# A change to a kernel

A Trainium2 kernel in raw Bass. Each change is traced through the code before it is run; then its result is given, and at the end why.

## The inputs

From the reference program:

~~~python
D_MODEL = 1024
BATCH = 1
SEQ = 1024
DEPTH = 1
DEC_BATCH = 8
DEC_SEQ = 8
PAST_LEN = 1024
PAGE_SIZE = 128
N_BRANCH = 3
BRANCH_W = 512
CONV_W = BRANCH_W
CONV_K = 31
HG_HEADS = 4
HG_DK = 128
HG_DV = 128
HG_CHUNK = 64
ATT_HEADS = 8
ATT_HD = 64
Q_BLOCK = 128
PEER_HEADS = 8
N_KEYS = 128
N_EXPERTS = N_KEYS * N_KEYS
PEER_DK = 256
PEER_TOPK = 16
PEER_BLOCK = 128
FORGET_BIAS_INIT = 3.0
EPS = 1e-6
GATE_FLOOR = 1e-20
MASK_VALUE = -1e30
IN_SIZES = (2 * CONV_W, HG_HEADS * HG_DK, HG_HEADS * HG_DK, HG_HEADS * HG_DV, HG_HEADS * HG_DV,
            ATT_HEADS * ATT_HD, ATT_HEADS * ATT_HD, ATT_HEADS * ATT_HD, ATT_HEADS, N_BRANCH * D_MODEL)
IN_COLS = sum(IN_SIZES)
kernel_name = 'hybrid_conv_hgrn2_fox_peer_step'
~~~

The reference program's inputs, by name, type and shape:

~~~text
x_prompt: float32 [1, 1024, 1024]
x_sample: float32 [8, 8, 1024]
cache_k: float32 [1, 80, 128, 8, 64]
cache_v: float32 [1, 80, 128, 8, 64]
cache_logf: float32 [1, 80, 128, 8]
state_conv: float32 [1, 8, 30, 512]
state_hgrn: float32 [1, 8, 4, 128, 128]
page_table: int32 [8, 8]
norm1_g: float32 [1, 1024]
w_in: float32 [1, 1024, 7688]
conv_dw: float32 [1, 31, 512]
conv_db: float32 [1, 512]
conv_ln_g: float32 [1, 512]
conv_ln_b: float32 [1, 512]
hg_lb_logits: float32 [1, 512]
hg_norm_g: float32 [1, 128]
att_fb: float32 [1, 8]
w_branch: float32 [1, 3, 512, 1024]
w_out: float32 [1, 1024, 1024]
norm2_g: float32 [1, 1024]
peer_wq: float32 [1, 1024, 2048]
peer_keys: float32 [1, 8, 2, 128, 128]
peer_u: float32 [1, 16384, 1024]
peer_v: float32 [1, 16384, 1024]
final_g: float32 [1024]
~~~

## The kernel

This version passes the check below. Parts that the changes do not touch are left out, as marked.

~~~python
from contextlib import ExitStack
import numpy as np
import concourse.bass as bass
from concourse import mybir
F32, I32, U32 = mybir.dt.float32, mybir.dt.int32, mybir.dt.uint32
ALU, ACT, AX = mybir.AluOpType, mybir.ActivationFunctionType, mybir.AxisListType
P = 128
D = 1024
KD = D // P
SEQ, DB, DT = 1024, 8, 8
NS = DB * DT
T = SEQ + NS
NT = 9
# ... lines 14 to 24 left out
def after(n):
    return n + 1
# ... lines 27 to 34 left out
    def __init__(self, nc, ctx, psum=None):
        self.nc, self.ctx, self.psum, self.banks, self.sems, self.start = nc, ctx, psum, 0, [], []
        ctx.callback(self.clear)
    def sb(self, name, shape, dt=F32):
        return self.ctx.enter_context(self.nc.sbuf_tensor(name, shape, dt))
    def bank(self, name, banks=1):
# ... lines 41 to 64 left out
def stage_norm(nc, io, keep):
    with ExitStack() as ctx:
# ... lines 67 to 72 left out
        consts, sumsq, std, recip, scaled, turned, stored = (
# ... lines 74 to 108 left out
        def _(pe):
            pe.wait_ge(consts, after(48))
            for t in range(NT):
                pe.wait_ge(scaled, after(t + 1))
                if t >= 4:
                    pe.wait_ge(stored, after(t - 3))
# ... lines 115 to 117 left out
def stage_hgrn(nc, io, keep):
    with ExitStack() as ctx:
# ... lines 120 to 129 left out
        at = [m.sb(f"h_at{u}", [P, P]) for u in range(2)]
# ... lines 131 to 156 left out
        def _(sp):
            sp.dma_start(reset[:, :], io["c_reset"].partition_broadcast(P)).then_inc(consts, 16)
            sp.dma_start(masks[:, :, :], io["c_levels"]).then_inc(consts, 16)
            sp.dma_start(batch[:, :], io["c_batch"]).then_inc(consts, 16)
            sp.dma_start(lb[:, 0, :], io["hg_lb"]).then_inc(consts, 16)
            sp.dma_start(gain[:, :], io["hg_norm"]).then_inc(consts, 16)
# ... lines 163 to 176 left out
        def _(pe):
            pe.wait_ge(pool_done, after(1))
            with pe.Fori(0, 4) as i:
# ... lines 180 to 198 left out
                def scores(t):
# ... lines 200 to 213 left out
                    pe.transpose(p_turn[0:n, 0:P], ke[:, cols], keep["ident"][:, :]).then_inc(turn, 1)
                scores(0)
                pe.wait_ge(v_ok, after(3 * i + 3))
                for t in range(NT):
                    n = P if t < NT - 1 else NS
                    if t < NT - 1:
# ... lines 220 to 229 left out
                        for c in range(2):
                            pe.wait_ge(st_ok, after(17 * i + 2 * t + c + 1))
                            pe.matmul(p_o[:, c * 64:c * 64 + 64], state[:, (2 * t + c) % 4, :], qe[:, t * P + c * 64:t * P + c * 64 + 64],
                                      start=False, stop=(c == 1), skip_group_check=True).then_inc((s0_used, o_ps)[c], 1)
# ... lines 234 to 253 left out
        def _(act):
            act.wait_ge(consts, after(80))
            with act.Fori(0, 4) as i:
                act.wait_ge(y_ok, after(i))
# ... lines 258 to 273 left out
                for c in range(3):
                    act.wait_ge(v_z, after(3 * i + c + 1))
                    if c < 2:
                        act.activation(v[:, 4 * c:4 * c + 4, :], pz[3 + c][:, :].rearrange("p (a n) -> p a n", a=4), ACT.Copy).then_inc(v_ok, 1)
                    else:
                        act.activation(v[0:NS, 8, :], pz[5][0:NS, 0:P], ACT.Copy).then_inc(v_ok, 1)
# ... lines 280 to 282 left out
                for t in range(NT):
# ... lines 284 to 287 left out
                    act.activation(keT[0:n, t % 2, :], p_turn[0:n, 0:P], ACT.Copy).then_inc(turned, 1)
                    act.wait_ge(o_ps, after(NT * i + t + 1))
                    act.activation(o[:, t * P:t * P + n], p_o[:, 0:n], ACT.Copy).then_inc(o_ok, 1)
# ... lines 291 to 297 left out
        def _(dve):
            lk = Link(dve, link)
            dve.wait_ge(consts, after(80))
# ... lines 301 to 309 left out
            with dve.Fori(0, 4) as i:
                dve.wait_ge(f_ok, after(3 * i + 3))
                dve.tensor_scalar(f[:, :], f[:, :], lb[:, 6, bass.ds(i, 1)], lb[:, 5, bass.ds(i, 1)], ALU.mult, ALU.add).then_inc(tmp_ok, 1)
                dve.wait_ge(tmp_ok, after(2 * i + 1))
                dve.tensor_scalar(lf[:, :], f[:, :], 1e-20, None, ALU.max).then_inc(fm_ok, 1)
                dve.tensor_scalar(k[:, :], f[:, :], -1.0, 1.0, ALU.mult, ALU.add).then_inc(k_ok, 1)
                dve.wait_ge(lf_ok, after(i + 1))
                dve.tensor_tensor_scan(b[:, :], reset[:, :], lf[:, :], 0.0, ALU.mult, ALU.add).then_inc(b_ok, 1)
# ... lines 318 to 342 left out
                def pick(t):
# ... lines 344 to 352 left out
                    dve.tensor_reduce(at[t % 2][0:n, 0:n], picked[0:n, first:, 0:n].rearrange("p l t -> p t l"), AX.X, ALU.add).then_inc(at_ok, 1)
                pick(0)
                for t in range(NT):
                    if t < NT - 1:
                        for c in range(2):
# ... lines 358 to 364 left out
                            dve.scalar_tensor_tensor(state[:, (2 * t + c + 1) % 4, :], state[:, (2 * t + c) % 4, :], decay[:, end:end + 1],
                                                     p_ds[c][:, 0:P], ALU.mult, ALU.add).then_inc(st_ok, 1)
                        pick(t + 1)
                    else:
                        dve.wait_ge(v_ok, after(3 * i + 3))
# ... lines 370 to 389 left out
                last.then_inc(y_ok, 1)
RING = 6
HEADS, TOPK = 8, 16
EXPERTS = HEADS * TOPK
# ... lines 394 to 408 left out
    def wait(self, back=0):
# ... lines 410 to 418 left out
class Plan:
    def __init__(self, g, start, conv, merge, tap, out, query):
        self.g, self.start, self.tap = g, start, tap
        self.tiles = [(j, 3 * g + j, P if 3 * g + j < 8 else NS) for j in range(3)]
# ... lines 423 to 425 left out
        self.units, self.at = [], start
# ... lines 427 to 446 left out
        self.at = max(self.at, self.one("L", 1).slot + 8)
# ... lines 448 to 464 left out
    def add(self, kind, n, step):
# ... lines 466 to 474 left out
        self.tiles = 3 if g < 2 else 2
# ... lines 476 to 500 left out
PLAN0, PLAN1 = Plan(0, START + 20, 10, 8, 20, 5, 4), Plan(1, FOX1.end, 4, 3, 12, 3, 3)
SAMPLE = PLAN1.end + 6
FOX2 = FoxPlan(2, SAMPLE + DB * BATCH + 14, 7, 3)
FOXES, PLANS = (FOX0, FOX1, FOX2), (PLAN0, PLAN1, Plan(2, FOX2.end, 4, 3, 11, 3, 2))
# ... lines 505 to 510 stand in the diff
    first = CHOOSE.get(t, 14)
    return slots_to(max(t - 1, 0)) + first + (at - 14) * (118 - first) // 104
def stage_experts(nc, io, keep):
    with ExitStack() as ctx:
        m = Place(nc, ctx, keep["psum"])
        ident, xT, branch, groups = keep["ident"], keep["xT"], keep["branch"], keep["groups"]
        ring = m.sb("p_ring", [P, RING, 2 * D])
# ... lines 518 to 530 stand in the diff
        tmp = m.sb("t_tmp", [P, 6 * GW])
        th, qT, s_ev = ([tmp[:, (2 * x + u) * GW:(2 * x + u + 1) * GW] for u in range(2)] for x in range(3))
        tails, taps, ln, mean_w = m.sb("c_tails", [P, 4, HALO]), m.sb("c_taps", [P, 4, CONV_K + 1]), m.sb("c_ln", [P, 2, 4]), m.sb("c_mean_w", [P, P])
        acc = [m.bank(f"p_acc{u}", 2) for u in range(2)]
# ... lines 535 to 537 left out
        scratch = [ring[:, :, :].rearrange("p r n -> p (r n)"), groups[0], groups[1]]
# ... lines 539 to 545 left out
        hT, hx = xT, groups[2][0:NS, 16 * 320:16 * 320 + D].rearrange("p (k n) -> p k n", k=KD)
# ... lines 547 to 556 left out
        lfc, c_all = tmp[0:64, 0:W], tmp[0:64, W:2 * W + NS]
        nmax, rsum, rinv = m.sb("g_nmax", [P, 1]), m.sb("g_rsum", [P, 1]), m.sb("g_rinv", [P, 1])
        sps = m.psum[:, 2048:2048 + W + NS]
        po, pt_new = m.psum[:, 3136:3264], m.psum[:, 3264:3392]
# ... lines 561 to 567 stand in the diff
        e1 = kbias = cand[:, :, :, :].rearrange("p a b c -> p (a b c)")[:, 0:T]
        lf = groups[2][:, 5120:5120 + T]
        def fox_parts(plan):
            g, n, keys = plan.g, plan.full, plan.off + plan.full
# ... lines 572 to 577 left out
            cuts = [flat[:, at + sum(sizes[:x]):at + sum(sizes[:x + 1])] for x in range(13)]
# ... lines 579 to 585 left out
        row_loaded = [m.sem(f"p_row_loaded{n}") for n in range(RING)]
        w_loaded = [m.sem(f"t_w_loaded{u}") for u in range(3)]
        (x_loaded, s_loaded, h_loaded, halo_loaded) = (m.sem("p_" + x + "_loaded") for x in "x s h halo".split())
        xnb_loaded = [m.sem(f"p_xnb_loaded{u}") for u in range(2)]
        k_loaded, v_loaded = [m.sem(f"g_k{u}_loaded") for u in range(2)], m.sem("g_v_loaded")
        lf_loaded = [m.sem(f"g_lf_loaded{n}") for n in range(PAGES)]
# ... lines 592 to 600 stand in the diff
        (mean_set, tanh_ok, glu_ok, c_link, tails_ps, tail_ok, mean_ps, cen_ok, sq_ok, var_ps, std_ok, rec_ok, nrm_ok, sw_ok) = (
            m.sem("c_" + x) for x in "mean_set tanh_ok glu_ok c_link tails_ps tail_ok mean_ps cen_ok sq_ok var_ps std_ok rec_ok nrm_ok sw_ok".split())
        (idx_tmp, lf_ok, zeroed, c_ok, cn_ok, bk_ok, bq0, bq_ok, qr_ok, sc_ps, max_ok, exp_ok, ri_ok, diag_ok, ta_ps, tb_ps, ta_ok, tb_ok, tn_ok,
         pv, o_ok) = (
            m.sem("g_" + x) for x in (
                "idx_tmp lf_ok zeroed c_ok cn_ok bk_ok bq0 bq_ok qr_ok sc_ps max_ok exp_ok ri_ok diag_ok ta_ps tb_ps ta_ok tb_ok tn_ok pv o_ok").split())
        fw_loaded = [m.sem(f"f_w{u}_loaded") for u in range(3)]
        (af_loaded, fk_loaded, fvl_loaded, fc_loaded) = (m.sem("f_" + x + "_loaded") for x in "af k v c".split())
        (f_consts, af_z, af_ok, e1_ok, lf_ok2, cs_ok, kbias_ok, lft, lft_ok, cs_stored, f_stored, fq_z, fk_z, fv_z, fq_ok, fk_ok, fv_ok,
         fkt_ps, fkt_ok, fbq_ok, fs_ps, fmax, fexp, fri, fdiag, fta_ps, ftb_ps, fta_ok, ftb_ok, fpv, fo_ok, new_ok, knew_ok) = (
            m.sem("f_" + x) for x in (
                "consts af_z af_ok e1_ok lf_ok cs_ok kbias_ok lft lft_ok cs_stored stored q_z k_z v_z q_ok k_ok v_ok kt_ps kt_ok bq_ok "
                "s_ps max exp ri diag ta_ps tb_ps ta_ok tb_ok pv o_ok new_ok knew_ok").split())
# ... lines 614 to 618 left out
        def chunk_of(plan, unit):
            return FIRST[plan.g] + sum(2 if x.kind == "C" else 1 for x in plan.filled[:unit.z])
# ... lines 621 to 648 left out
        def released(sp, k):
            g = sum(k >= x for x in BASES[1:])
# ... lines 651 to 679 left out
        def fox_stores(g, i):
            return (0, 30, 50)[g] + (7, 5, 2)[g] * i + (2 if g == 0 and i else 0)
        def fox_sp(sp, plan):
# ... lines 683 to 692 left out
            else:
# ... lines 694 to 698 left out
                sp.wait_ge(f_stored, after(16 * fox_stores(g, 0)))
# ... lines 700 to 703 left out
            for i in range(4):
# ... lines 705 to 723 left out
                if g < 2:
                    for hh in range(2):
                        sp.dma_start(io["kT_scratch"][i * P + hh * 64:i * P + hh * 64 + 64, off:end], kf[hh][own[hh], off:end]).then_inc(f_stored, 16)
                    sp.dma_start(io["v_scratch"].rearrange("(t p) c -> p t c", p=P)[:, 3 * g:3 * g + nt, rows(i)],
                                 vf[:, 3 * g:3 * g + nt, :]).then_inc(f_stored, 16)
                for src, name in ((vf[:, 3 * g:3 * g + nt, :], "new_v"), (kt[:, 0:nt, :], "new_k")):
                    sp.dma_start(io[name + "_prompt"].rearrange("a b (t p) h d -> p (a b t) (h d)", p=P)[:, 3 * g:3 * g + nt, rows(i)],
                                 src).then_inc(f_stored, 16)
                if g == 0:
                    for src, name in ((v_new[:, rows(i)], "new_v"), (k_tok_s[:, rows(i)], "new_k")):
                        sp.dma_start(io[name + "_sample"].rearrange("a b t h d -> (a b t) (h d)")[:, rows(i)], src).then_inc(f_stored, 16)
                if g == 0 and i == 0:
                    sp.wait_ge(lft_ok, after(2))
                    with nc.allow_non_contiguous_dma(reason="8 values per token"):
                        sp.dma_start(io["new_logf_prompt"].rearrange("a b (t p) h -> p (a b t) (h)", p=P), lf_tok[:, 0:8, :]).then_inc(f_stored, 16)
                        sp.dma_start(io["new_logf_sample"].rearrange("a b t h -> (a b t) h"), lf_tok[0:NS, 8, :]).then_inc(f_stored, 16)
# ... lines 740 to 805 left out
        def fox_pe(pe, plan):
# ... lines 807 to 809 left out
            def scores(i, n):
# ... lines 811 to 826 left out
                pe.matmul(wide[:, t * P:(t + 1) * P], ident[:, :], causal[:, :], start=False, stop=True,
                          skip_group_check=True).then_inc(fs_ps, 1)
            def turn(i, n, half):
# ... lines 830 to 840 left out
                last.then_inc((fta_ps, ftb_ps)[half], 1)
# ... lines 842 to 877 left out
        def fox_act(act, plan):
# ... lines 879 to 881 left out
            def turned(i, n, half):
# ... lines 883 to 885 left out
                act.wait_ge((fta_ps, ftb_ps)[half], after((u, plan.long_before(i, n))[half] + 1))
                act.wait_ge(fpv, after(max(u - (1 if plan.twice else 0), 0)))
                end = (t + 1) * P
                if half == 0:
                    act.activation(ptf[x][:, 0:min(end, 512)], pb[2][:, 0:min(end, 512)], ACT.Copy).then_inc(fta_ok, 1)
                else:
                    act.activation(ptf[x][:, 512:end], pb[2][:, 0:end - 512], ACT.Copy).then_inc(ftb_ok, 1)
# ... lines 893 to 901 left out
            if g == 0:
# ... lines 903 to 910 left out
                act.activation(e1[:, :], e1[:, :], ACT.Exp, scale=-1.0).then_inc(e1_ok, 1)
                act.wait_ge(e1_ok, after(2))
                act.activation(e1[:, :], e1[:, :], ACT.Ln, bias=1.0).then_inc(e1_ok, 1)
            for i in range(4):
# ... lines 915 to 917 left out
                if g == 0:
                    act.activation(q_new[:, i, :], pb[0][:, GW:GW + NS], ACT.Copy, scale=0.125).then_inc(new_ok, 1)
# ... lines 920 to 925 left out
                act.wait_ge(f_stored, after(16 * fox_stores(g, i)))
                if g == 0:
                    act.activation(v_new[:, rows(i)], pb[2][0:NS, 3 * P:4 * P], ACT.Copy).then_inc(new_ok, 1)
                act.activation(vf[:, 3 * g:3 * g + nt, :], pb[2][:, 0:full].rearrange("p (t c) -> p t c", t=nt), ACT.Copy).then_inc(fv_ok, 1)
                if g == 0 and i == 0:
                    act.wait_ge(lft, after(1))
                    act.activation(lf_tok[:, 0:8, :], banks[0][3].rearrange("p (t h) -> p t h", t=8)[:, :, 0:8], ACT.Copy).then_inc(lft_ok, 1)
                    act.activation(lf_tok[0:NS, 8, :], banks[0][0][0:NS, 0:8], ACT.Copy).then_inc(lft_ok, 1)
# ... lines 934 to 952 left out
        def fox_dve(dve, plan):
# ... lines 954 to 961 left out
            def shares(i, n):
# ... lines 963 to 968 left out
                dve.tensor_scalar(df[x], ident[:, :], frinv[:, x:x + 1], None, ALU.mult).then_inc(fdiag, 1)
# ... lines 970 to 973 left out
            if g == 0:
# ... lines 975 to 985 left out
                dve.tensor_scalar(kbias[:, :], cs[:, :], row_coef[:, 0:1], row_coef[:, 1:2], ALU.mult, ALU.add).then_inc(kbias_ok, 1)
# ... lines 987 to 990 left out
            for i in range(4):
# ... lines 992 to 1002 left out
                dve.wait_ge(f_stored, after(16 * fox_stores(g, i)))
# ... lines 1004 to 1034 left out
        def trunk_sp(sp, plan):
            g = plan.g
            if g == 2:
                for i in range(2):
                    yield plan.start - 2
                    sp.wait_ge(fo_ok, after(32))
                    sp.wait_ge(f_stored, after(16 * 58))
# ... lines 1042 to 1102 left out
        def units_pe(pe, plan):
            g, n = plan.g, plan.width
            for unit in plan.units:
# ... lines 1106 to 1136 left out
                elif unit.kind == "T":
# ... lines 1138 to 1142 left out
                    pe.transpose(gate[0:NS, P:2 * P], glu_s, ident[:, :]).then_inc(tails_ps, 1)
# ... lines 1144 to 1207 left out
        def units_act(act, plan):
            g, n = plan.g, plan.width
            for unit in plan.units:
                if unit.kind in "CM":
# ... lines 1212 to 1218 left out
                    if unit.kind == "M":
                        act.activation(out, banks[g][unit.gate][:, 0:n], ACT.Tanh, scale=0.5).then_inc(th_ok, 1)
                    else:
                        act.activation(out, banks[g][unit.gate][:, 0:n], ACT.Tanh, scale=0.5).then_inc(tanh_ok, 1)
                        act.wait_ge(tanh_ok, after(4 * g + unit.n + 1))
                        act.activation(out, out, ACT.Copy, scale=0.5, bias=0.5).then_inc(th_ok, 1)
                elif unit.kind == "T":
# ... lines 1226 to 1228 left out
                    act.activation(tail_s[:, unit.n * P:(unit.n + 1) * P], banks[g][unit.gate][0:NS, P:2 * P], ACT.Copy).then_inc(tail_ok, 1)
# ... lines 1230 to 1237 left out
        def swish_act(act, plan):
            g = plan.g
            yield plan.one("L", 1).slot + 6
            if g == 0:
                act.wait_ge(consts, after(16 * CONSTS))
            act.wait_ge(nrm_ok, after(g + 1))
            for i in range(4):
                act.activation(branch[g][:, i, :], branch[g][:, i, :], ACT.Silu, scale=ln[:, 0, i:i + 1], bias=ln[:, 1, i:i + 1]).then_inc(sw_ok, 1)
        def rest_act(act, plan):
            g, n = plan.g, plan.width
            def turned(j, t, nj):
                yield plan.norm + 3 * j + 8
                act.wait_ge(xt_ps, after(3 * g + j + 1))
                act.activation(xnT[g][:, :, j * P:j * P + nj], pairs[g][j % 2].rearrange("p (k n) -> p k n", k=KD)[:, :, 0:nj], ACT.Copy).then_inc(xt_ok, 1)
            for j, t, nj in plan.tiles:
# ... lines 1253 to 1260 left out
                act.activation(stat[0:nj, j, 1:2], stat[0:nj, j, 0:1], ACT.Sqrt, scale=1.0 / D, bias=keep["eps"][0:nj, 0:1]).then_inc(sd_ok, 1)
# ... lines 1262 to 1264 left out
            def s_copy(c):
# ... lines 1266 to 1271 left out
                if first:
                    act.activation(s[:, c, :], banks[g][2 + c % 2][:, 0:P], ACT.Copy).then_inc(s_part, 1)
                if plan.full < GW:
                    act.activation(s_ev[c % 2][0:NS, 2 * P:GW], banks[g][2 + c % 2][0:NS, 2 * P:GW], ACT.Copy).then_inc(s_part, 1)
                act.activation(s_ev[c % 2][:, first:plan.full], banks[g][2 + c % 2][:, first:plan.full], ACT.Copy).then_inc(s_ok, 1)
            for c in range(16):
# ... lines 1278 to 1280 left out
                act.activation(qT[c % 2][:, 0:n], banks[g][c % 2][:, 0:n], ACT.Copy).then_inc(q_ok, 1)
# ... lines 1282 to 1284 left out
        def units_dve(dve, ch, plan):
            g, n = plan.g, plan.width
            for unit in plan.of("M"):
# ... lines 1288 to 1294 left out
                if nb == 1:
                    dve.scalar_tensor_tensor(to, gate, 1.0, value, ALU.add, ALU.mult).then_inc(mg_ok, 1)
                else:
# ... lines 1298 to 1300 left out
                    dve.tensor_tensor(to, to, gate, ALU.add).then_inc(mg_ok, 1)
        def conv_ops(g):
            return (0, 132, 264, 524)[g]
        def conv_dve(dve, ch, plan):
            g, n, full = plan.g, plan.width, plan.full
            for i in range(4):
# ... lines 1307 to 1309 left out
                if i == 0 and g:
                    dve.wait_ge(h_stored, after(16 * 3 * g))
                    dve.wait_ge(f_stored, after(16 * (50, 58)[g - 1]))
# ... lines 1313 to 1334 left out
                if g == 0 and i == 0:
                    dve.wait_ge(consts, after(16 * CONSTS))
# ... lines 1337 to 1358 left out
        def rest_dve(dve, plan):
            g, n = plan.g, plan.width
            for cc in range(8):
# ... lines 1362 to 1365 left out
                if plan.full < GW:
                    to = hx[0:NS, cc, :]
                    dve.scalar_tensor_tensor(to, banks[g][cc % 4][0:NS, 2 * P:GW], 0.5, to, ALU.mult, ALU.add).then_inc(res_part, 1)
                to = hT[g][:, cc, 0:plan.full]
                dve.scalar_tensor_tensor(to, banks[g][cc % 4][:, 0:plan.full], 0.5, to, ALU.mult, ALU.add).then_inc(res_ok, 1)
            for j, t, nj in plan.tiles:
                yield plan.norm + 3 * j + 3
                if g == 0 and j == 0:
                    dve.wait_ge(consts, after(16 * CONSTS))
# ... lines 1375 to 1379 left out
        def choose_sp(sp, t, u):
# ... lines 1381 to 1385 left out
            if t >= 2:
                sp.wait_ge(dot_ok, after(slots_to(t - 1)))
            sp.dma_start(xn[:, u, :], io["xn_scratch"][t * P:(t + 1) * P, :]).then_inc(xnb_loaded[u], 16)
            if t:
                yield choose_at(t, 12)
                if t >= 2:
                    sp.wait_ge(acc_ps, after(t - 1))
                for half in range(2):
                    sp.wait_ge(s_stored[half], after(16 * s_stored_by(g, 16)))
                sp.wait_ge(idx_ok, after(t))
# ... lines 1396 to 1409 left out
            ch.wait()
            ch(dve.max_index(ind[:, 8:16], val[:, 8:16], values))
            yield
        def choose_dve(dve, ch, t, u):
# ... lines 1414 to 1419 stand in the diff
                if t == 0:
                    dve.wait_ge(s_part, after(c + 1))
                for n, _ in enumerate(top16(dve, ch, s[:, c, :], sv[:, c, :], si[:, c, :])):
                    yield choose_at(t, 14 + (5 * c + n + 1) * 50 // 80)
# ... lines 1424 to 1426 left out
            ch(dve.tensor_tensor(cand[:, :, :, :], pairs[:, :, 0, :].unsqueeze(3).broadcast_to(shape),
                                 pairs[:, :, 1, :].unsqueeze(2).broadcast_to(shape), ALU.add))
            yield choose_at(t, 66)
            for hd in range(HEADS):
                for n, _ in enumerate(top16(dve, ch, cand[:, hd, :, :].rearrange("p a b -> p (a b)"), top[:, hd, :], pos[:, hd, :])):
                    yield choose_at(t, 66 + (5 * hd + n + 1) * 24 // 40)
            for half in range(2):
                yield choose_at(t, 91 + 8 * half)
                ch.wait()
                if half == 0:
# ... lines 1437 to 1442 left out
                yield choose_at(t, 93 + 8 * half)
# ... lines 1444 to 1446 left out
                yield choose_at(t, 95 + 8 * half)
                of_half = si_f[:, :, :].rearrange("p (h s) k -> p h s k", s=2)[:, :, half, :]
                ch.wait()
                ch(dve.tensor_tensor(cand[:, :, :, :], cand[:, :, :, :], of_half.unsqueeze(2).broadcast_to(shape), ALU.mult))
                yield choose_at(t, 97 + 8 * half)
                ch.wait()
                ch(dve.tensor_reduce(e_f[:, half, :, :], cand[:, :, :, :], AX.X, ALU.add))
            yield choose_at(t, 107)
            ch.wait()
            ch(dve.scalar_tensor_tensor(e_f[:, 0, :, :], e_f[:, 0, :, :], float(P), e_f[:, 1, :, :], ALU.mult, ALU.add))
            ch.wait()
            dve.tensor_copy(idx[:, u, :].rearrange("p (h k) -> p h k", h=HEADS), e_f[:, 0, :, :]).then_inc(idx_ok, 1)
            wv = w[:, u, :].rearrange("p (h k) -> p h k", h=HEADS)
            dve.tensor_tensor(wv, top[:, :, :], top[:, :, 0:1].broadcast_to([P, HEADS, TOPK]), ALU.subtract).then_inc(wd_ok, 1)
            yield choose_at(t, 113)
            dve.wait_ge(we_ok, after(t + 1))
            dve.tensor_reduce(wsum[:, :, :], wv, AX.X, ALU.add).then_inc(w_ok, 1)
            dve.wait_ge(w_ok, after(3 * t + 1))
            dve.reciprocal(wsum[:, :, :], wsum[:, :, :]).then_inc(w_ok, 1)
            dve.wait_ge(w_ok, after(3 * t + 2))
            dve.tensor_tensor(wv, wv, wsum[:, :, :].broadcast_to([P, HEADS, TOPK]), ALU.mult).then_inc(w_ok, 1)
            if t == 8:
                dve.wait_ge(idx_ok, after(t + 1))
                dve.wait_ge(w_ok, after(3 * t + 3))
                for x in (idx, w):
                    dve.tensor_copy(x[NS:P, u, 0:EXPERTS // 2], x[NS:P, u, EXPERTS // 2:EXPERTS]).then_inc(halved, 1)
        def choose_act(act, t, u):
            yield choose_at(t, 110)
            act.wait_ge(wd_ok, after(t + 1))
            act.activation(w[:, u, :], w[:, u, :], ACT.Exp).then_inc(we_ok, 1)
        def finish_sp(sp, t, u, n):
            base = slots_to(t + 1)
# ... lines 1479 to 1486 stand in the diff
            sp.dma_start(y, hbuf[0:n, :]).then_inc(stored, 16)
# ... lines 1488 to 1494 stand in the diff
            act.activation(hbuf[0:n, :], acc[u][0:n, :], ACT.Square, accum_out=stat_f[0:n, 0:1]).then_inc(fss, 1)
            act.wait_ge(fss, after(t + 1))
            act.activation(stat_f[0:n, 1:2], stat_f[0:n, 0:1], ACT.Sqrt, scale=1.0 / D, bias=keep["eps"][0:n, 0:1]).then_inc(fsd, 1)
        def finish_pe(pe, t, u, n):
            yield slots_to(t + 1) + 7
# ... lines 1500 to 1507 stand in the diff
                                     start=False, stop=(k % 4 == 3 and part == P // n - 1), is_transpose=True, skip_group_check=True)
            last.then_inc(acc_ps, 1)
        def finish_dve(dve, t, u, n):
            yield slots_to(t + 1) + 13
            dve.wait_ge(fsd, after(t + 1))
            dve.reciprocal(stat_f[0:n, 1:2], stat_f[0:n, 1:2]).then_inc(frs, 1)
            dve.wait_ge(frs, after(t + 1))
            dve.scalar_tensor_tensor(hbuf[0:n, :], acc[u][0:n, :], stat_f[0:n, 1:2], gain_f[0:n, :], ALU.mult, ALU.mult).then_inc(y_ok, 1)
# ... lines 1516 to 1552 left out
        def sample_pe(pe):
            for b in range(DB):
# ... lines 1555 to 1579 left out
                for half in range(2):
                    yield at + 12 + half
                    pe.wait_ge(diag_ok, after(b + 1))
                    pe.wait_ge(*((tb_ok, after(b)), (ta_ok, after(b + 1)))[half])
# ... lines 1584 to 1588 left out
                    last.then_inc((ta_ps, tb_ps)[half], 1)
# ... lines 1590 to 1605 left out
        def sample_act(act):
            for b in range(DB):
# ... lines 1608 to 1613 left out
                for half in range(2):
                    yield at + 13 + half
                    act.wait_ge((ta_ps, tb_ps)[half], after(b + 1))
                    act.wait_ge(pv, after(b))
                    act.activation(pT[:, 4 * half:4 * half + 4, :], pb[3].rearrange("p (n r) -> p n r", n=4), ACT.Copy).then_inc((ta_ok, tb_ok)[half], 1)
                act.activation(pT[0:NS, 8, :], pt_new[0:NS, :], ACT.Copy).then_inc(tn_ok, 1)
        def sample_dve(dve):
            for b in range(DB):
# ... lines 1622 to 1631 left out
                dve.tensor_scalar(diag, ident[:, :], rinv[:, 0:1], None, ALU.mult).then_inc(diag_ok, 1)
# ... lines 1633 to 1640 left out
        def prepare(dve, b):
# ... lines 1642 to 1652 left out
            dve.tensor_tensor_scan(c_all[:, 0:W], ones[0:64, 0:1].broadcast_to([64, W]), lfc, 0.0, ALU.mult, ALU.add).then_inc(c_ok, 1)
            dve.wait_ge(c_ok, after(b + 1))
            dve.tensor_scalar(c_all[:, W:W + NS], c_new[:, :], c_all[:, W - 1:W], None, ALU.add).then_inc(cn_ok, 1)
# ... lines 1656 to 1661 left out
            dve.tensor_tensor(bias_q, bias_q, sel[:, 0, :], ALU.add).then_inc(bk_ok, 1)
            yield at
            dve.wait_ge(bk_ok, after(b + 1))
            dve.tensor_scalar(c_all, c_all, row_coef[0:64, 0:1], row_coef[0:64, 1:2], ALU.mult, ALU.add).then_inc(bq_ok, 1)
# ... lines 1666 to 1668 left out
        def _(sp):
            first = [Pace(fox_sp(sp, FOX0)), Pace(trunk_sp(sp, PLANS[0]))]
            for dst, src in ((gain2, "norm2_g"), (gain_f, "final_g"), (pages, "page_table")):
                sp.dma_start(dst[:, :], io[src].partition_broadcast(P)).then_inc(consts, 16)
            for dst, src in ((iota, "c_iota16"), (taps, "conv_taps"), (ln, "conv_ln"), (lane, "c_lane"), (sel, "c_sel"), (mask_new, "c_mask")):
                sp.dma_start(dst[:], io[src]).then_inc(consts, 16)
# ... lines 1675 to 1678 left out
            Pace(choose_sp(sp, 0, 0)).to(EXPERTS)
            trunk = [Pace(fox_sp(sp, FOX1)), Pace(trunk_sp(sp, PLANS[1])), Pace(sample_sp(sp)), Pace(fox_sp(sp, FOX2)), Pace(trunk_sp(sp, PLANS[2]))]
            ends = []
            for t, u, n, slots in tiles():
                work = trunk + ends + ([Pace(choose_sp(sp, t + 1, 1 - u))] if t < 8 else [])
                for c in range(slots):
                    for x in work:
                        x.to(slots_to(t) + c)
                ends = [Pace(finish_sp(sp, t, u, n))]
            ends[0].to(slots_to(9) + EXPERTS)
            sp.wait_ge(stored, after(16 * TILES))
            sp.wait_ge(tails_stored, after(16 * (2 + DB)))
            sp.wait_ge(f_stored, after(16 * 58))
        @block.gpsimd
        def _(pool):
# ... lines 1694 to 1699 left out
            for t, u, n, slots in tiles():
                if t < 8:
                    pool.wait_ge(idx_ok, after(t + 1))
                else:
                    pool.wait_ge(halved, after(2))
# ... lines 1705 to 1711 stand in the diff
        @block.tensor
        def _(pe):
            first = [Pace(fox_project(pe, FOX0)), Pace(fox_pe(pe, FOX0)), Pace(units_pe(pe, PLANS[0])), Pace(rest_pe(pe, PLANS[0]))]
            for at in range(START, 0):
# ... lines 1716 to 1718 left out
                     Pace(fox_project(pe, FOX2)), Pace(fox_pe(pe, FOX2)), Pace(units_pe(pe, PLANS[2])), Pace(rest_pe(pe, PLANS[2]))]
            ends = []
            for t, u, n, slots in tiles():
                if t >= 2:
# ... lines 1723 to 1734 stand in the diff
            ends[0].to(slots_to(9) + EXPERTS)
        @block.scalar
        def _(act):
            first = [Pace(fox_act(act, FOX0)), Pace(units_act(act, PLANS[0])), Pace(swish_act(act, PLANS[0])), Pace(rest_act(act, PLANS[0]))]
# ... lines 1739 to 1741 left out
            Pace(choose_act(act, 0, 0)).to(EXPERTS)
# ... lines 1743 to 1745 left out
            for t, u, n, slots in tiles():
                if t < 8:
                    act.wait_ge(w_ok, after(3 * t + 3))
                else:
                    act.wait_ge(halved, after(2))
                work = ends + trunk + ([Pace(choose_act(act, t + 1, 1 - u))] if t < 8 else [])
                for c in range(slots):
                    at = slots_to(t) + c
                    g = at % RING
                    act.wait_ge(dot_ok, after(at + 1))
# ... lines 1756 to 1764 stand in the diff
            ends[0].to(slots_to(9) + EXPERTS)
        @block.vector
        def _(dve):
            ch, t_ch, c_ch, g_ch = Chain(dve, link), Chain(dve, t_link), Chain(dve, c_link), Chain(dve, idx_tmp)
            first = [Pace(fox_dve(dve, FOX0)), Pace(units_dve(dve, t_ch, PLANS[0])), Pace(conv_dve(dve, c_ch, PLANS[0])), Pace(rest_dve(dve, PLANS[0]))]
            for at in range(START, 0):
                for x in first:
# ... lines 1772 to 1777 stand in the diff
            g_ch(dve.tensor_copy(lane_f[:, :], lane[:, :]))
            g_ch.wait()
            g_ch(dve.tensor_scalar(idx_f, pages_f, 8.0, lane_f[:, 1:2], ALU.mult, ALU.add))
            g_ch.wait()
# ... lines 1782 to 1786 left out
            for t, u, n, slots in tiles():
                work = ends + trunk + ([Pace(choose_dve(dve, ch, t + 1, 1 - u))] if t < 8 else [])
                dve.wait_ge(xnb_loaded[u], 16 * (t // 2 + 1))
                for c in range(slots):
                    at = slots_to(t) + c
                    g = at % RING
# ... lines 1793 to 1798 stand in the diff
            ends[0].to(slots_to(9) + EXPERTS)
OUTPUTS = (
    ("y_prompt", (1, SEQ, D)), ("y_sample", (DB, DT, D)),
    ("new_k_prompt", (1, 1, SEQ, 8, 64)), ("new_v_prompt", (1, 1, SEQ, 8, 64)), ("new_logf_prompt", (1, 1, SEQ, 8)),
# ... lines 1803 to 1806 left out
def build(nc, io, stages):
    with ExitStack() as ctx:
        m = Place(nc, ctx)
        for name, width in (("h_scratch", D), ("xn_scratch", D), ("s_scratch", 2 * D), ("v_scratch", 512)):
# ... lines 1811 to 1813 left out
        keep = {"ident": m.sb("ident", [P, P]), "eps": m.sb("eps", [P, 1]),
                "psum": ctx.enter_context(nc.psum_tensor("psum", [P, 8 * 512], F32))}
# ... lines 1816 to 1824 left out
def laid_out(inputs):
    a = {k: np.asarray(v) for k, v in inputs.items()}
    w = a["w_in"][0].reshape(KD, P, -1).transpose(1, 0, 2)
    def tiles(starts, width=P):
        return np.concatenate([w[:, :, s:s + width].reshape(P, KD * width) for s in starts])
    out = {}
    out["x_all"] = np.concatenate([a["x_prompt"][0], a["x_sample"].reshape(NS, D), np.zeros((TP - T, D), np.float32)])
# ... lines 1832 to 1837 left out
    wb = a["w_branch"][0].reshape(3, 4, P, D).transpose(0, 2, 1, 3)
    out["w_merge"] = np.concatenate([
        np.concatenate([wb[n][:, :, P * i:P * (i + 1)], w[:, :, 4616 + D * n + P * i:4616 + D * n + P * (i + 1)]], 1)
# ... lines 1841 to 1894 left out
    io = {k: nc.dram_tensor("in_" + k, v.shape, mybir.dt.from_np(v.dtype), kind="ExternalInput").ap() for k, v in arrays.items()}
    for name, shape in OUTPUTS:
        io[name] = nc.dram_tensor("out_" + name, shape, F32, kind="ExternalOutput").ap()
# ... lines 1898 to 1900 left out
~~~

## The check

Each version is built for the chip and then run in the instruction-level simulator with its race detector on. The run must end, and the outputs must be finite and agree with the reference within bounds. A version can fail by a data race, a semaphore race, a deadlock, NaN or inf, wrong values, a read of memory that it has not written, or a refusal by the build. The simulator fills memory that was never written with NaN and refuses most reads of bytes that still belong to an earlier tile.

## Change 1, to the kernel above

~~~diff
--- before.py
+++ after.py
@@ -505,6 +505,10 @@
 CHOOSE = {3: PLAN1.end - 253, 6: PLANS[2].end - 637}
 def tiles():
     return [(t, t % 2, P, EXPERTS) for t in range(8)] + [(8, 0, NS, EXPERTS // 2)]
+def by_dve(c):
+    return c >= 28 and c % 3 == 2
+def summed(at, dve):
+    return sum(by_dve(x % EXPERTS) == dve for x in range(at))
 def slots_to(t):
     return min(t * EXPERTS, 8 * EXPERTS + EXPERTS // 2)
 def choose_at(t, at):
@@ -518,13 +522,14 @@
         xn, cand = m.sb("p_xn", [P, 2, D]), m.sb("p_cand", [P, HEADS, TOPK, TOPK])
         hbuf, gain2, gain_f = m.sb("p_h", [P, D]), m.sb("p_gain2", [P, D]), m.sb("p_gain_f", [P, D])
         s = cand[:, :, :, :].rearrange("p a b c -> p (a b c)").rearrange("p (c n) -> p c n", c=16)
-        yT = s[:, 0:KD, :]
+        yT, h_in, v_sum = s[:, 0:KD, :], s[:, KD:2 * KD, :].rearrange("p c n -> p (c n)"), hbuf
         sv, si = m.sb("p_sv", [P, 16, TOPK]), m.sb("p_si", [P, 16, TOPK], U32)
         si_f = m.sb("p_si_f", [P, 16, TOPK])
         top, pos, pos2 = m.sb("p_top", [P, HEADS, TOPK]), m.sb("p_pos", [P, HEADS, TOPK], U32), m.sb("p_pos2", [P, HEADS, TOPK], U32)
         pos_f, e_f = m.sb("p_pos_f", [P, HEADS, TOPK]), m.sb("p_e_f", [P, 2, HEADS, TOPK])
         w, idx = m.sb("p_w", [P, 2, EXPERTS]), m.sb("p_idx", [P, 2, EXPERTS], U32)
         wsum, iota = m.sb("p_wsum", [P, HEADS, 1]), m.sb("p_iota", [P, TOPK])
+        fold = m.sb("p_fold", [P, NS])
         hid, gl, act_w = m.sb("p_hid", [P, RING]), m.sb("p_gl", [P, RING]), m.sb("p_act_w", [P, RING])
         stat, stat_f = m.sb("t_stat", [P, 3, 2]), m.sb("p_stat_f", [P, 2])
         wst = [m.sb(f"t_w{u}", [P, 12 * P]) for u in range(3)]
@@ -561,7 +566,7 @@
         c_new, q_new, k_new, v_new = keep["c_new"], keep["q_new"], keep["k_new"], keep["v_new"]
         own, other = (slice(0, 64), slice(64, P)), (slice(64, P), slice(0, 64))
         heads, causal, fb = m.sb("f_heads", [P, 2, 8]), m.sb("f_causal", [P, P]), m.sb("f_fb", [P, 1])
-        lf_tok = m.sb("f_lf_tok", [P, NT, 8])
+        lf_tok = top[:, :, :].rearrange("p h k -> p (h k)")[:, 0:NT * 8].rearrange("p (t h) -> p t h", h=8)
         fnmax, frsum, frinv = m.sb("f_nmax", [P, 2]), m.sb("f_rsum", [P, 2]), m.sb("f_rinv", [P, 2])
         w_fox, w_af = [groups[1][:, 3072:4096], groups[1][:, 6144:7168], groups[2][:, 2560:3584]], hbuf
         af = cs = xn[:, :, :].rearrange("p u n -> p (u n)")[:, 0:T]
@@ -592,9 +597,9 @@
         h_stored, xn_stored = m.sem("t_h_stored"), [m.sem(f"t_xn_stored{j}") for j in range(3)]
         s_stored = [m.sem(f"t_s_stored{u}") for u in range(2)]
         stored, tails_stored = m.sem("p_stored"), m.sem("c_tails_stored")
-        (consts, halved, row_free, dot_ok, gl_ok, act_ok, v_ok, yT_ok, acc_ps, y_ok, link, idx_ok, wd_ok, we_ok, w_ok, fss, fsd, frs) = (
+        (consts, halved, row_free, part_ok, dot_ok, gl_ok, act_ok, v_ok, yT_ok, acc_ps, y_ok, link, idx_ok, wd_ok, we_ok, w_ok, fss, fsd, frs) = (
             m.sem("p_" + x) for x in (
-                "consts halved row_free dot_ok gl_ok act_ok v_ok yT_ok acc_ps y_ok link idx_ok wd_ok we_ok w_ok fss fsd frs").split())
+                "consts halved row_free part_ok dot_ok gl_ok act_ok v_ok yT_ok acc_ps y_ok link idx_ok wd_ok we_ok w_ok fss fsd frs").split())
         (g_z, v_z, th_ok, mg_ok, o_ps, res_ok, ss_ok, sd_ok, rs_ok, xn_ok, xt_ps, xt_ok, q_ps, q_ok, s_ps, s_part, s_ok, t_link, res_part) = (
             m.sem("t_" + x) for x in (
                 "g_z v_z th_ok mg_ok o_ps res_ok ss_ok sd_ok rs_ok xn_ok xt_ps xt_ok q_ps q_ok s_ps s_part s_ok t_link res_part").split())
@@ -1414,6 +1419,8 @@
             yield choose_at(t, 14)
             if t:
                 dve.wait_ge(s_loaded, 16 * t)
+            else:
+                dve.wait_ge(f_stored, after(16 * fox_stores(1, 0)))
             ch.wait()
             ch(dve.memset(sv[:, :, :], 0.0))
             for c in range(16):
@@ -1479,8 +1486,9 @@
             g = t // 3
             yield base + 1
             sp.wait_ge(h_stored, after(16 * (3 * (g + 1) + (g == 2))))
-            sp.wait_ge(stored, after(16 * t))
-            sp.dma_start(hbuf[0:n, :], io["h_scratch"][t * P:t * P + n, :]).then_inc(h_loaded, 16)
+            if t < 8:
+                sp.wait_ge(idx_ok, after(t + 2))
+            sp.dma_start(h_in[0:n, :], io["h_scratch"][t * P:t * P + n, :]).then_inc(h_loaded, 16)
             yield base + 18
             sp.wait_ge(y_ok, after(t + 1))
             y = io["y_prompt"][0, t * P:(t + 1) * P, :] if t < 8 else io["y_sample"].rearrange("b t d -> (b t) d")
@@ -1488,7 +1496,7 @@
         def finish_act(act, t, u, n):
             base = slots_to(t + 1)
             yield base + 4
-            act.wait_ge(row_free, after(slots_to(t + 1)))
+            act.wait_ge(row_free, after(summed(slots_to(t + 1), False)))
             act.activation(yT[:, :, :], acc[u].rearrange("p (k n) -> p k n", k=KD), ACT.Copy).then_inc(yT_ok, 1)
             yield base + 10
             act.wait_ge(acc_ps, after(t + 1))
@@ -1500,8 +1508,12 @@
             pe.wait_ge(h_loaded, 16 * (t + 1))
             pe.wait_ge(yT_ok, after(t + 1))
             for hf in range(2):
-                pe.matmul(acc[u][0:n, hf * 512:(hf + 1) * 512], ident[0:n, 0:n], hbuf[0:n, hf * 512:(hf + 1) * 512],
+                pe.matmul(acc[u][0:n, hf * 512:(hf + 1) * 512], ident[0:n, 0:n], h_in[0:n, hf * 512:(hf + 1) * 512],
                           start=True, stop=False, skip_group_check=True)
+            pe.wait_ge(part_ok, after(summed(slots_to(t + 1), True)))
+            for hf in range(2):
+                pe.matmul(acc[u][0:n, hf * 512:(hf + 1) * 512], ident[:, :] if n == P else fold[:, :], v_sum[:, hf * 512:(hf + 1) * 512],
+                          start=False, stop=False, skip_group_check=True)
             for k in range(KD):
                 for part in range(P // n):
                     last = pe.matmul(acc[u][0:n, k * P:(k + 1) * P], yT[:, k, part * n:part * n + n], ident[:, :],
@@ -1705,7 +1717,8 @@
                 for c in range(slots):
                     at = slots_to(t) + c
                     if at >= RING:
-                        pool.wait_ge(row_free, after(at - RING + 1))
+                        dve = by_dve((at - RING) % EXPERTS)
+                        pool.wait_ge(part_ok if dve else row_free, after(summed(at - RING + 1, dve)))
                     pool.indirect_dma_start(ring[:, at % RING, :], None, io["peer_uv"],
                                             bass.IndirectOffsetOnAxis(ap=idx[:, u, c:c + 1], axis=0)).then_inc(row_loaded[at % RING], 16)
                     work.to(at)
@@ -1723,12 +1736,13 @@
                     pe.wait_ge(y_ok, after(t - 1))
                 for c in range(slots):
                     at = slots_to(t) + c
-                    pe.wait_ge(v_ok, after(at + 1))
-                    for k in range(KD):
-                        last = pe.matmul(acc[u][:, k * P:(k + 1) * P], ring[:, at % RING, D + k * P:D + (k + 1) * P], ident[:, :],
-                                         start=(c == 0 and k % 4 == 0), stop=(c == slots - 1 and k % 4 == 3), is_transpose=True,
-                                         skip_group_check=True)
-                    last.then_inc(row_free, 1)
+                    if not by_dve(c):
+                        pe.wait_ge(v_ok, after(summed(at + 1, False)))
+                        for k in range(KD):
+                            last = pe.matmul(acc[u][:, k * P:(k + 1) * P], ring[:, at % RING, D + k * P:D + (k + 1) * P], ident[:, :],
+                                             start=(c == 0 and k % 4 == 0), stop=(c == slots - 1 and k % 4 == 3), is_transpose=True,
+                                             skip_group_check=True)
+                        last.then_inc(row_free, 1)
                     for x in ends + trunk:
                         x.to(at)
                 ends = [Pace(finish_pe(pe, t, u, n))]
@@ -1756,9 +1770,10 @@
                     act.activation(gl[:, g:g + 1], hid[:, g:g + 1], ACT.Gelu).then_inc(gl_ok, 1)
                     act.wait_ge(gl_ok, after(at + 1))
                     act.activation(act_w[:, g:g + 1], gl[:, g:g + 1], ACT.Copy, scale=w[:, u, c:c + 1]).then_inc(act_ok, 1)
-                    act.wait_ge(act_ok, after(at + 1))
-                    act.wait_ge(row_loaded[g], 16 * (at // RING + 1))
-                    act.activation(ring[:, g, D:2 * D], ring[:, g, D:2 * D], ACT.Copy, scale=act_w[:, g:g + 1]).then_inc(v_ok, 1)
+                    if not by_dve(c):
+                        act.wait_ge(act_ok, after(at + 1))
+                        act.wait_ge(row_loaded[g], 16 * (at // RING + 1))
+                        act.activation(ring[:, g, D:2 * D], ring[:, g, D:2 * D], ACT.Copy, scale=act_w[:, g:g + 1]).then_inc(v_ok, 1)
                     for x in work:
                         x.to(at)
                 ends = [Pace(finish_act(act, t, u, n))]
@@ -1772,6 +1787,7 @@
                     x.to(at)
             Pace(choose_dve(dve, ch, 0, 0)).to(EXPERTS)
             dve.wait_ge(zeroed, after(1))
+            dve.tensor_tensor(fold[:, :], ident[:, 0:NS], ident[:, NS:P], ALU.add)
             dve.wait_ge(s_stored[0], after(16 * 8))
             dve.wait_ge(s_stored[1], after(16 * 8))
             g_ch(dve.tensor_copy(pages_f, pages[:, :]))
@@ -1793,6 +1809,16 @@
                     dve.wait_ge(row_loaded[g], 16 * (at // RING + 1))
                     dve.tensor_tensor_reduce(out=ring[:, g, 0:D], in0=ring[:, g, 0:D], in1=xn[:, u, :], scale=1.0, scalar=0.0,
                                              op0=ALU.mult, op1=ALU.add, accum_out=hid[:, g:g + 1]).then_inc(dot_ok, 1)
+                    if c and by_dve(c - 1):
+                        b = (at - 1) % RING
+                        dve.wait_ge(act_ok, after(at))
+                        dve.wait_ge(part_ok, after(summed(at - 1, True)))
+                        if summed(at - 1, True) == summed(slots_to(t), True):
+                            dve.wait_ge(stored, after(16 * t))
+                            dve.tensor_scalar(v_sum[:, :], ring[:, b, D:2 * D], act_w[:, b:b + 1], None, ALU.mult).then_inc(part_ok, 1)
+                        else:
+                            dve.scalar_tensor_tensor(v_sum[:, :], ring[:, b, D:2 * D], act_w[:, b:b + 1], v_sum[:, :],
+                                                     ALU.mult, ALU.add).then_inc(part_ok, 1)
                     for x in work:
                         x.to(at)
                 ends = [Pace(finish_dve(dve, t, u, n))]
~~~

### Trace

1. The hunks in order.
 - Helpers `by_dve(c)` (c = 29, 32, ..., 125) and `summed(at, dve)`.
 - `h_in` is the second half of `cand`; `v_sum` is `hbuf`; new `fold` is [P, 64].
 - `lf_tok` becomes a view of `top`.
 - New semaphore `part_ok`.
 - `choose_dve` at t = 0 waits on `f_stored`.
 - `finish_sp` loads h into `h_in`, waiting on `idx_ok` instead of `stored`.
 - `finish_act` counts `row_free` through `summed`.
 - `finish_pe` reads `h_in`, waits `part_ok`, and adds two matmuls over `v_sum`.
 - Pool waits on `part_ok` or `row_free`.
 - PE and ACT skip their row work for DVE slots.
 - DVE writes `fold`, and accumulates slot c-1 into `v_sum` during slot c.

2. Counts. A full tile has 29, 32, ..., 125, which is 33 DVE slots and 95 PE slots. Tile 8 has 29, ..., 62, which is 12 and 52. Tile 8 starts at 1024 and 1024 % 128 = 0, so `summed(x % EXPERTS)` agrees with `by_dve(c)`. Is the last DVE slot ever left uncombined? Slot 125 is combined at c = 126, and slot 62 at c = 63, the last of 64. None is lost. Slots 127 and 63 belong to PE (127 % 3 = 1, 63 % 3 = 0), so `stop=(c == slots - 1 ...)` still occurs. Slot 0 is PE, so `start=True` still occurs.

3. Ring reuse. Pool at `at` = 35 reuses slot 29. `by_dve(29)` is true, so it waits `part_ok >= after(summed(30, True))` = after(1), the combine of slot 29. At 36 it waits `row_free >= after(summed(31, False))` = after(30), slot 30 on PE. At 1024+0 it reuses 1018, c = 122, a DVE slot, waiting after(7*33+32) = after(263). That is right. Does `part_ok` also cover the dot's use of the row? The combine waits `act_ok >= after(at)`, which follows `gl_ok`, which follows `dot_ok`. Covered.

4. Can `act_w[:, b]` be overwritten before the combine reads it? ACT writes column g for slot at+6 only after that slot's dot. That dot waits `row_loaded`, whose gather waited on `part_ok` for slot at. Closed. The combine reads `ring[:, b, D:2*D]`, whose `row_loaded` DVE already waited for in slot at-1, before the dot.

5. The accumulation chain. At c = 30 of tile t, `summed(at - 1, True)` = 33t equals `summed(slots_to(t), True)`, so `tensor_scalar` overwrites `v_sum`. At c = 33 it is 33t+1; the wait `part_ok >= after(33t+1)` holds the read-modify-write until the previous write has landed. The Trainium skill's page "VectorE: DVE Perf Modes" warns that order on that engine alone does not protect a read-after-write; this semaphore does. All operands are fp32 SBUF tensors starting at partition 0, with a [P, 1] scalar, so they are legal.

6. `hbuf` has several users. In finish(t), PE reads it, ACT writes Square into it after `acc_ps >= after(t+1)`, DVE writes y, and SP stores it. Could PE still be reading when Square writes? `acc_ps` is on the last transpose, issued after the `v_sum` matmuls, and the skill's TensorE page states that matmuls complete in program order. Could tile t+1's first combine overwrite the y being stored? With its own t it waits `stored >= after(16 * t)`, so all earlier stores have landed. Could Square of tile t hit the store of t-1? The chain stored, combine, `part_ok`, PE, `acc_ps`, ACT orders it. For tile 0 the earlier content is `w_af`, read by PE for the forget projection. That projection feeds ACT's e1 and then DVE's `kbias`, before slot 30. Whether omitted trunk lines use `hbuf` is not visible.

7. Can the wait at c = 30 lock? The store of t-1 is issued by SP at `slots_to(t) + 18`, needing `y_ok` from DVE at slot +13. Both lie before +30. SP in that stretch also executes `choose_sp(t+1)` at about +12, except for tiles 3 and 6, which `CHOOSE` sets later, waiting `acc_ps >= after(t)`, from PE at +7, and `dot_ok` up to `slots_to(t)`. PE at +7 waits `part_ok` for the previous tile, complete at its c = 126. No cycle in the printed lines. The combine's wait on ACT for slot at-1 requires only ACT work through at-2, behind DVE's own position.

8. `h_in` in `cand`. During tile t, `choose_dve(t+1)` uses `cand` until the second `tensor_reduce` (near 105). `idx_ok` for it is the (t+2)th increment, behind two `ch.wait()` calls. SP waits `idx_ok >= after(t + 2)` for t < 8. At t = 8 there is no further choose. Is the previous read of `h_in` ordered for t = 8, with the `stored` wait removed? SP itself waited `y_ok >= after(8)` in finish_sp(7); `y_ok` follows `fss`, then `acc_ps`, so PE has finished. Next, choose_sp(t+2) refills s behind `acc_ps >= after(t + 1)` in these terms, so `h_in` is read by then. `yT` covers floats 0-1023 and `h_in` floats 1024-2047: disjoint.

9. `lf_tok` in `top`: 72 of 128 floats. It is written by ACT in FOX0 and read by two stores among FOX0's 7*4+2 = 30. `top` is first written in choose_dve(0), now behind `f_stored >= after(480)`. Can FOX1's stores fill that count early? All 30 are needed before FOX1's SP passes its own `f_stored` wait for after(480). Can it lock? FOX0 stands only in the `first` lists, which precede choose in SP's and DVE's programs. Closed.

10. `finish_pe`. For n = 128: h, then `ident.T @ v_sum`, then the transposed `yT`, all accumulating after `start=True` on each bank. For n = 64: fold[p, m] is 1 where p % 64 = m, so `fold.T @ v_sum` adds partition m and m+64, matching the existing `P // n` = 2 transposes. K = 128, M = 64, N = 512 is one bank. `yT` was copied out first (`yT_ok`), and `row_free` reaches 95(t+1) only when every PE slot is in. `v_sum` is written on all 128 partitions.

11. `fold` is written by a `tensor_tensor` with no `then_inc`. Who orders PE's read? PE reads it only in tile 8's finish, after `part_ok >= after(8*33+12)` = after(276). That increment comes from a DVE instruction far later; the skill calls that queue strict FIFO, and hundreds of semaphore-waiting Vector instructions lie between. `ident` is already used by DVE in FOX0's `df`. The order is carried through a later instruction of the same engine; this is the least directly synchronised access, but it holds on an in-order engine.

12. Other counts: `v_ok` is incremented on non-DVE slots only and PE waits `summed(at + 1, False)`, which matches. Space changes by +256 - 288 = -32 bytes per partition. One semaphore more brings the printed names of this stage to about 147, against the 256 on the core, of which some are reserved. `part_ok` is made in the same group as `dot_ok`, so the `after` convention matches.

13. Weighing. No printed line gives a fault. The riskiest new access is the overwrite of `hbuf` at c = 30, closed by `dve.wait_ge(stored, after(16 * t))`. What remains is the unincremented `fold` write and unseen users of `hbuf`. The forecast is a pass.

Verdict before the run: it passes the check (chance of passing: 83 in 100).

### Result

The version passed the check. It also gave the right result on a Trainium2 chip.

## Why change 1 passed

A near version failed with a data race:

~~~text
PsumBankConflict: PSUM bank conflict (core 0): PE WRITE(psum) and the earlier PE WRITE(psum) both use PSUM bank 0, partitions 0-31, and nothing orders them: the earlier instruction is PE instruction #11868 and engine PE is only synchronized with PE instructions through #11865. PSUM collision: two Tensor Engine matmuls from different row tiles (stationary operands at SBUF partitions 0 and 64, tiling mode 64x64) write the same PSUM bank quadrant (partitions 0-63 and 0-63) without ordering. The PE array runs different row tiles of one tiling mode concurrently; on trn2 this is NRT error 1004 (PSUM_COLLISION) at 4 or more fp32 columns per matmul and silently wrong sums at 1-2 columns.
[cut]
~~~

From that version to this one (the hunks that bear on the fault; 2 others are left out):

~~~diff
--- before.py
+++ after.py
@@ -530,4 +530,5 @@
         w, idx = m.sb("p_w", [P, 2, EXPERTS]), m.sb("p_idx", [P, 2, EXPERTS], U32)
         wsum, iota = m.sb("p_wsum", [P, HEADS, 1]), m.sb("p_iota", [P, TOPK])
+        fold = m.sb("p_fold", [P, NS])
         hid, gl, act_w = m.sb("p_hid", [P, RING]), m.sb("p_gl", [P, RING]), m.sb("p_act_w", [P, RING])
         stat, stat_f = m.sb("t_stat", [P, 3, 2]), m.sb("p_stat_f", [P, 2])
@@ -1510,7 +1513,6 @@
             pe.wait_ge(part_ok, after(summed(slots_to(t + 1), True)))
             for hf in range(2):
-                for half in range(P // n):
-                    pe.matmul(acc[u][0:n, hf * 512:(hf + 1) * 512], ident[half * n:half * n + n, half * n:half * n + n],
-                              v_sum[half * n:half * n + n, hf * 512:(hf + 1) * 512], start=False, stop=False, skip_group_check=True)
+                pe.matmul(acc[u][0:n, hf * 512:(hf + 1) * 512], ident[:, :] if n == P else fold[:, :], v_sum[:, hf * 512:(hf + 1) * 512],
+                          start=False, stop=False, skip_group_check=True)
             for k in range(KD):
                 for part in range(P // n):
@@ -1786,4 +1788,5 @@
             Pace(choose_dve(dve, ch, 0, 0)).to(EXPERTS)
             dve.wait_ge(zeroed, after(1))
+            dve.tensor_tensor(fold[:, :], ident[:, 0:NS], ident[:, NS:P], ALU.add)
             dve.wait_ge(s_stored[0], after(16 * 8))
             dve.wait_ge(s_stored[1], after(16 * 8))
~~~

The easiest place to break is tile 8 in `finish_pe`, where n = 64 and the 128 partitions of `v_sum` must be added into 64 output partitions. The near version did this with `for half in range(P // n)`. For each `hf` it issued two K = 64 matmuls with stationary operands at partitions 0 and 64, both writing `acc[u][0:n, ...]` in the same bank. The message names exactly that: stationary operands at 0 and 64, tiling mode 64x64, the same PSUM bank quadrant, and no ordering between the PE instructions.

The rule comes from the message and from the Trainium skill's PSUM page. Two Tensor Engine writes from different row tiles of one tiling mode must not meet in one bank and quadrant without a wait or an explicit drain to order them, although matmuls of one queue start and complete in program order.

This version uses `ident[:, :] if n == P else fold[:, :]` with `v_sum[:, ...]`. Each of the two banks (512 fp32 columns per `hf`) gets one K = 128 matmul over `v_sum`, so no second row tile exists. `fold` is the sum of `ident[:, 0:NS]` and `ident[:, NS:P]`, so partitions m and m+64 both feed output m, which is the same sum. The other K = 64 matmul there, for `h_in`, sits at partition 0 only. PE first reads `fold` behind the tile-8 `part_ok` wait, long after DVE wrote it. This version also gave the right result on the chip.

The trace in hindsight. The forecast was right. Step 10 decided it: it worked out that `fold.T @ v_sum` gives the right sum with K = 128, M = 64. It did not name the row-tile rule, so the real risk was closed only by shape. One number there is false: "`row_free` reaches 95(t+1) only when every PE slot is in". At tile 8 `summed(slots_to(9), False)` is 8·95 + 52 = 812, not 855. The other counts hold. Step 6 left unseen users of `hbuf` open, and step 11 rested on the order of the DVE queue for `fold`. The simulator pass and the right result on the chip show no failure from either.

To carry over. When a partial last tile makes a matmul split its contraction over partition halves into one output, check whether the operands start in different row tiles and write one PSUM bank and quadrant. If they do, program order on the Tensor Engine does not protect the sum; one full-K matmul with a folded identity avoids the second row tile.
